# A change to a kernel

A Trainium2 kernel in raw Bass. Each change is traced through the code before it is run; then its result is given, and at the end why.

## The inputs

From the reference program:

~~~python
D_MODEL = 1024
BATCH = 1
SEQ = 256
DEPTH = 1
HEAD_DIM = 64
N_HEADS_DIL = 8
N_HEADS_MOBA = 8
N_HEADS_SELF = N_HEADS_DIL + N_HEADS_MOBA
DIL_WIDTH = N_HEADS_DIL * HEAD_DIM
MOBA_WIDTH = N_HEADS_MOBA * HEAD_DIM
MIX_WIDTH = DIL_WIDTH + MOBA_WIDTH
DILATION_PAIRS = ((128, 1), (512, 4), (2048, 16))
MOBA_BLOCK = 256
MOBA_TOPK = 3
MOBA_QCHUNK = 16
N_BUCKETS = 32
MAX_DISTANCE = 2048
N_MEM = 256
N_HEADS_MEM = 4
HEAD_DIM_MEM = D_MODEL // N_HEADS_MEM
D_FF = 2816
CONV_WIDTH = 3
EPS = 1e-6
NEG_INF = -1e30
DEPTH_2 = 2
GRID_W = 64
CTX_LEN = 256
N_Q_HEADS = 8
N_KV_HEADS = 2
GQA_GROUP = N_Q_HEADS // N_KV_HEADS
HEAD_DIM_2 = 128
ATTN_WIDTH = N_Q_HEADS * HEAD_DIM_2
KV_WIDTH = N_KV_HEADS * HEAD_DIM_2
ROPE_THETA = 10000.0
ROPE_FREQS = HEAD_DIM_2 // 4
Q_BLOCK = 128
ATTN_SCALE = 1.0 / math.sqrt(HEAD_DIM_2)
GMLP_WIDTH = D_MODEL
GMLP_GROUPS = 4
GMLP_GROUP_DIM = GMLP_WIDTH // GMLP_GROUPS
CHUNK = 128
CONV_WIDTH_2 = D_MODEL
CONV_KERNEL = 31
N_BRANCHES = 3
def setup_inputs(seed=0):
    out = dict(first_inputs(seed))
    for name, value in second_inputs(seed + 1).items():
        if name != "x":
            out[name + "_2"] = value
    return out
def setup_inputs(seed=0):
    import zlib
    import numpy as np
    out = dict(_drawn_inputs(seed))
    spreads = {}
    factors = {'g_out_dil': 4.975,
     'g_out_moba': 4.935,
     'g_cross': 8.0,
     'g_mem': 8.0,
     'g_ffn': 4.575,
     'conv_b': 6.783,
     'ctx_2': 2.95,
     'q_norm_g_2': 8.0,
     'k_norm_g_2': 8.0,
     'conv_b_2': 7.782,
     'conv_norm_b_2': 8.0}
    for name, (base, spread) in spreads.items():
        noise = np.random.default_rng([zlib.crc32(name.encode()), seed]).standard_normal(out[name].shape)
        drawn = base * np.exp(spread * noise) if base else spread * noise
        out[name] = __import__('jax').numpy.asarray(drawn.astype(out[name].dtype))
    for name, factor in factors.items():
        out[name] = (out[name] * factor).astype(out[name].dtype)
    return out
~~~

## The kernel

This version passes the check below. Parts that the changes do not touch are left out, as marked.

~~~python
import math
from contextlib import ExitStack
import numpy as np
import concourse.bass as bass
from concourse import mybir
F32 = mybir.dt.float32
F32R = mybir.dt.float32r
I32 = mybir.dt.int32
ALU = mybir.AluOpType
ACT = mybir.ActivationFunctionType
AX = mybir.AxisListType
P = 128
S = 256
D = 1024
KT = D // P
NQ = 4
NW = 512
RING, LEAD = 5, 2
# ... lines 19 to 29 left out
Q_OFF, K_OFF = 0, 1024
# ... lines 31 to 34 left out
class Step:
    def __init__(self, kind, after=None, **args):
        self.kind, self.after = kind, after or {}
        self.of = args.get("of")
        self.l, self.s, self.h, self.g = args.get("l"), args.get("s"), args.get("h"), args.get("g")
        self.c, self.j, self.half = args.get("c"), args.get("j"), args.get("half")
        self.res, self.xn, self.src, self.dst = args.get("res"), args.get("xn"), args.get("src"), args.get("dst")
        self.slot, self.own, self.out = args.get("slot"), args.get("own"), args.get("out")
        self.scale, self.shift, self.imm, self.banks = (args.get(k) for k in ("scale", "shift", "imm", "banks"))
        self.ready, self.wait, self.tab, self.tk = (args.get(k) for k in ("ready", "wait", "tab", "tk"))
        self.rq, self.rk, self.gv, self.gu = (args.get(k) for k in ("rq", "rk", "gv", "gu"))
# ... lines 46 to 51 stand in the diff
        self.evac, self.w, self.n0, self.typ = (args.get(k) for k in ("evac", "w", "n0", "typ"))
        self.k0, self.nk, self.cols, self.units, self.aux = (args.get(k) for k in ("k0", "nk", "cols", "units", "aux"))
def toeplitz_constants():
    d = np.arange(384) - (P - 1)
# ... lines 56 to 75 left out
def make_plan():
    jobs = []
    def job(evac, w, n0, typ, slot, k0=0, nk=KT, n=NW, ready=None, **args):
        units = {8: [[0, 1], [2, 3], [4, 5], [6, 7]], 6: [[0, 1], [2, 3], [4], [5]],
                 "low": [[0], [1], [2], [3]], "high": [[4], [5], [6], [7]]}[nk]
        jb = Step("job", evac=evac, w=w, n0=n0, typ=typ, slot=slot, k0=k0, nk=nk, cols=n, units=units,
                             ready=ready or {}, aux=[[], [], [], []], **args)
        jobs.append(jb)
        return jb
    def put(jb, q, kind, **args):
        p = Step(kind, **args)
        jb.aux[q].append(p)
        return p
# ... lines 89 to 92 left out
    def transposed(jb, q, src, slot, ready, scale=None, shift=None, imm=1.0, banks=(0, 1, 2, 3)):
        return put(jb, q, "T", src=src, slot=slot, scale=scale, shift=shift, imm=imm, banks=banks,
                   after={"pe": ready})
    def ada_group(*places, solo=False, early=False):
        for jb, q in places:
            jb.aux[q].insert(len(jb.aux[q]) if early else 0, Step("ada", solo=solo, early=early or solo))
# ... lines 99 to 105 stand in the diff
    j_qa.ready = u
    j_qa.first, j_qa.aux[0] = [j_qa.aux[0][:1], [], j_qa.aux[0][1:], []], []
    put(j_qa, 1, "pp_c")
    j_ka = job("cp", "w_in", 512, "W", 0, ready=u, dst=("qT", 1))
# ... lines 110 to 114 left out
    j_va.after = {"act": [("pp_cols2", None, 0, 1)]}
    j_qb = job("cp", "w_in", 1536, "W", 0, ready=u, dst=("RA", 0))
    j_qb.after = {"act": [("t_pe", t_m, 4, 4)]}
# ... lines 118 to 123 left out
    j_vm0.after = {"act": [("pn_xn", st_m, 2, 2)]}
# ... lines 125 to 128 left out
        for i, (jb, q) in enumerate(slots):
# ... lines 130 to 143 left out
        ada_group(*odd[4 * i:4 * i + 4], solo=True)
    y_ready = {0: [("yn_lo", None, 0, 1)], 2: [("yn_lo", None, 0, 2)]}
    j_oa = [job("res", "w_out", n * NW, "A", 2, nk="low", ready={0: y_ready[0]}, res="x") for n in range(2)]
# ... lines 147 to 154 stand in the diff
    j_q0 = job("cp", "w_q", 0, "W", 0, ready=quarters(t_c), dst=("qT", 0))
    j_q1 = job("cp", "w_q", 512, "W", 0, dst=("qT", 1))
    j_ma = [job("res", "w_o", n * NW, "A", 1, nk="low", res="x") for n in range(2)]
    j_mb = [job("res", "w_o", n * NW, "A", 1, nk="high", res="x") for n in range(2)]
# ... lines 159 to 171 left out
    for half, jbs in enumerate((j_ma, j_mb)):
        for jb in jbs:
            jb.ready = {2 * i: [("ma_lo", mas[2 * half + i], 1, 1)] for i in range(2)}
# ... lines 175 to 181 stand in the diff
        slot = 1 + (c // 2) % 2
        gj = job("cgate", "w_gate", c * NW, "W", 0, n=n, ready=quarters(t_f), c=c)
        uj = job("up", "w_up", c * NW, "W", 0, n=n, c=c, out=slot)
        uj.gate = gj
        return uj
    def down(k, ups, nk):
        r = {0: [("up_lo", ups[0], 1, 1)], 2: [("up_lo", ups[1], 1, 1)]}
        jbs = []
        for n in range(2):
            jbs.append(job("res", "w_down", n * NW, "A", 1 + k % 2, k0=k * KT, nk=nk, ready=r, res="x"))
        return jbs
    def mods(jb, jt, l, s):
        m = put(jb, 0, "modfin", l=l, s=s)
        put(jt, 0, "modT", of=m)
    ups = [gate_up(c) for c in range(4)]
    ups[0].gate.aux[0].append(st_f)
    ups[0].gate.aux[0].append(t_f)
    for u_ in ups[0:4]:
        ada_group(*[(jb, q) for jb in (u_.gate, u_) for q in (1, 3)])
    d0 = down(0, ups[0:2], 8)
    ups += [gate_up(c) for c in range(4, 6)]
    ada_group(*[(jb, q) for jb in d0 for q in (1, 3)])
    mods(ups[4], ups[5].gate, 0, "c")
# ... lines 205 to 212 stand in the diff
    CONV_AT = {"x": [0, 0, 1, 2, 1, 3, 3, 0, 3, 4, 5, 5, 6, 6, 6, 6], "c": [2, 2, 0, 2, 1, 3, 3, 0, 2, 4, 4, 6, 6, 5, 6, 5]}
    CONV_PE_AT = [(name, q) for name in ("gate2", "gate3", "branch2") for q in range(3)]
    def glu_jobs(l, t_h, slot, half):
        a = job("glu_a", f"win{l}", CG_OFF + half * NW, "W", slot, half=half, ready=quarters(t_h))
        return a, job("glu_g", f"win{l}", CG_OFF + D + half * NW, "W", slot, half=half, of=a)
    def mixer(l, s, t_h, slots, tab=None, kvc=None, first=None):
# ... lines 219 to 241 left out
        ba, bg, co = pair(0, "attn", a_), pair(1, "gmlp", b_), pair(2, "conv", b_)
# ... lines 243 to 254 left out
        kv.after = {"act": [("gl_o", gg0, 1, 1)]}
        rk = put(q0, 0, "rk", of=kv, s=s, tab=tab)
        q0.after = {"act": [("rk_done", rk, 1, 1)]}
        tk = put(q1, 2, "tk", of=rk, own=own)
        rq0 = put(q1, 0, "rq", of=q0, s=s, tab=tab)
        q1.after = {"act": [("rq_done", rq0, 1, 1)]}
        tq0 = put(ga1, 1, "tq", of=rq0, banks=(0, 1))
        rq1 = put(gg1, 0, "rq", of=q1, s=s, tab=tab)
        ga1.after = {"act": [("tk_pe", tk, 1, 1)]}
        gg1.after = {"act": [("rq_done", rq1, 1, 1)]}
# ... lines 265 to 286 left out
        ba[0].ready = ba[1].ready = {q: [("at_lo", at[2 * q + 1], 1, 1)] for q in range(NQ)}
# ... lines 288 to 295 left out
        ba[0].after = {"dve": [("sp_done", sp, 1, 1)]}
# ... lines 297 to 319 left out
        wo[0].ready = {q: [lo_of(t1 if q < 2 else t2, q + 1)] for q in range(NQ)}
        wo[0].after = {"dve": [("ln_lo", lo[1], 1, 1)]}
        return J, co, wo
    def ffn(l, s, host, wait, slot, qs=(0, 1, 2), jt=None):
# ... lines 324 to 330 stand in the diff
        def up2(c):
            f1.append(f10 if f10 and c == 0 else job("relu2", f"ff1{l}", c * NW, "W", i_, c=c, out=(o1, o2)[(c // 2) % 2], ready=quarters(t)))
        def dn(k):
            rr = {0: [("r2_lo", f1[2 * k], 1, 1)], 2: [("r2_lo", f1[2 * k + 1], 1, 1)]}
# ... lines 335 to 349 left out
    t_next = prenorm(d1[1], 2, d2[0], 2, 0, "c", 0, "RA", 0, [("ctx_in", None, 0, 16), ("cp_done", j_q0, 1, 1)])
# ... lines 351 to 358 left out
    t_next = prenorm(co[0], 0, wo[0], 3, 0, "x", 0, "qT", 2, [("fin_x", None, 0, 1)])
# ... lines 360 to 368 left out
    po_x = put(f10, 0, "po", res="x", wait=wo[1])
# ... lines 370 to 376 left out
    po_c = Step("po", res="c", wait=last_f2)
# ... lines 378 to 381 left out
    mods(f2[2], f2[3], 1, "x")
    t_c1 = prenorm(f2[4], 0, f2[5], 0, 1, "c", 0, "RA", 2, po=po_c)
    kvc = job("kv", "win1", K_OFF, "A", 2, ready=quarters(t_c1), own=0)
# ... lines 385 to 391 stand in the diff
    t = ffn(1, "x", f10, wo[1], 1, (0, 0, 0))
    f1, f2 = mlp_jobs(1, "x", t, (1, 0, 2), f10)
    tail = [Step("po", res="x", wait=f2[-1])]
    assert sum(p.kind == "ada" for jb in jobs for q in jb.aux for p in q) == LAYERS * 12 * NQ
    count = {}
    frees = dict(cp="cp_done", q="q_cp", kv="kv_cp", res="res_done", gelu="ge_out", glu_a="gl_a", glu_g="gl_th",
                 gate="ga_th", branch="br_out", relu2="r2_relu", acc0="ac_cp", acc="ac_add", accy="y_cp", ycp="y_cp",
                 cgate="cg_cp", up="up_mul")
    bank = {}
    def number(x, kind):
        x.n = count.get(kind, 0)
        count[kind] = x.n + 1
# ... lines 404 to 409 left out
    for jb in jobs + [None]:
        for p in ([x for q in (jb.first if jb is jobs[0] else []) + jb.aux for x in q] if jb else tail):
# ... lines 412 to 417 left out
            elif k in ("final", "gv_norm"):
                p.gb = gb_count
                gb_reader = {"final": ("fin_x", None, 0, 1), "gv_norm": ("gn_done", p, 1, 1)}[k]
            elif k == "T":
                assert 3 not in p.banks or not ad_open
# ... lines 423 to 428 stand in the diff
                    use(p, (3,), ("ad_cp", None, 0, p.n // NQ + 1))
                elif p.solo:
                    ad_adds += 1
# ... lines 432 to 501 left out
    for i, jb in enumerate(jobs):
        jb.i = i
        jb.two_back = jobs[i - 2] if i >= 2 else None
    units = [(jb, q) for jb in jobs for q in range(NQ)]
    stream = []
    for i, (jb, q) in enumerate(units):
        stream.append((jb, q))
        if i >= LEAD:
            host, host_q = units[i - LEAD]
            stream += [(p, None) for p in host.aux[host_q] if p.kind == "ada"]
    for at, (x, q) in enumerate(stream):
        if q is None:
            x.at = at
        else:
            x.at = [*x.at, at] if q else [at]
# ... lines 517 to 523 stand in the diff
mf_in mf_sum mf_pe mf_c mf_r mf_st gb_in q_cp kv_cp gqk_in rq_done rk_done tq_pe tq_cp tk_pe tk_cp
at_s at_nb at_p at_r at_pn at_tp at_pt at_pv at_hi at_lo
ge_sq ge_z ge_t ge_out gl_a gl_th gl_o gn_ss gn_done sp_pe sp_done
ln_mean ln_d ln_sq ln_vs ln_n ln_th ln_r ln_hi ln_lo ga_th br_out cv_first cv_done dg_ready dg_used dg_add ws_in ws_pe ws_cp
r2_relu r2_sq r2_hi r2_lo ac_cp ac_add y_add y_sq y_cp po_x out_st
act_step dve_step""".split()
def value(e):
    name, x, per, i = e
    return i if x is None else x.n * per + i
def build(nc, A, out):
    jobs, tail, stream = make_plan()
    with ExitStack() as ctx:
        def sb(name, shape, dt=F32):
            return ctx.enter_context(nc.sbuf_tensor(name, shape, dt))
        sem = {n: ctx.enter_context(nc.semaphore(n)) for n in SEMS}
# ... lines 539 to 541 left out
        used = [ctx.enter_context(nc.semaphore(f"unit_used{q}")) for q in range(NQ)]
# ... lines 543 to 548 left out
        res = {"x": sb("xres", [P, 2 * D]), "c": sb("cres", [P, 2 * D])}
        RA, RB = sb("RA", [P, 2 * D]), sb("RB", [P, 2 * D])
        qT = sb("qT", [P, 8 * S])
# ... lines 552 to 557 left out
        GB = sb("GB", [P, D])
# ... lines 559 to 568 left out
        st = sb("st", [P, 16, 16])
        den = sb("den", [P, 64])
        tabT = sb("tabT", [N_BUCKETS, HEADS1])
        gps = ctx.enter_context(nc.psum_tensor("gps", [P, 2, 2 * NW], F32))
        aps = ctx.enter_context(nc.psum_tensor("aps", [P, 4, NW], F32))
        mod_dram = nc.dram_tensor("mod_dram", [LAYERS, 4, 6 * D], F32)
        grow_dram = nc.dram_tensor("grow_dram", [LAYERS, 2, 2, D], F32)
        toep_dram = nc.dram_tensor("toep_dram", [HEADS1, 384], F32)
        flat = {"RA": RA, "RB": RB, "qT": qT, "Yc": Yc, "xres": res["x"], "cres": res["c"]}
        def rows(t):
            return t[:, :].rearrange("p (m d) -> p m d", m=2)
# ... lines 580 to 582 left out
        bias = kvb[:, :, :].rearrange("p a b -> p (a b)")[:, 0:2 * 4 * S].rearrange("p (g h j) -> p g h j", g=2, h=4)
# ... lines 584 to 598 left out
        def wait(eng, *events):
            for e in events:
                eng.wait_ge(sem[e[0]], value(e))
        def ev(name, x, per=1, i=1):
            return (name, x, per, i)
# ... lines 604 to 615 left out
        def tiles(ap, a):
            return ap.rearrange("p (a b) -> p a b", a=a)
# ... lines 618 to 635 left out
                        sp.wait_ge(sem["ad_used"], prev.n + 1)
# ... lines 637 to 645 left out
            sp.wait_ge(sem["out_st"], 32)
        @block.gpsimd
        def _(pool):
# ... lines 649 to 694 left out
                pool.wait_ge(sem["ad_st"], 64 * 12 * (p.l + 1))
# ... lines 696 to 731 left out
                    pool.wait_ge(sem["po_x"], 2 * p.po_before)
# ... lines 733 to 735 left out
            def ada(p):
                if p.j == NQ - 1:
                    pool.wait_ge(sem["ad_add"], p.adds) if p.solo else pool.wait_ge(sem["ad_cp"], p.n // NQ + 1)
# ... lines 739 to 741 left out
                                           stage[32 * h + v:32 * h + v + 65:64, :]).then_inc(sem["ad_st"], 16)
            stages = dict(wsT=ws_load, ada=ada, toep=toep, ba=ba, ctx_load=ctx_load, modfin=modfin, modT=mod_t, gb=gb, tab=tab)
# ... lines 744 to 749 left out
        def _(pe):
# ... lines 751 to 754 left out
            def pp_c(p):
# ... lines 756 to 773 left out
                pe.wait_ge(sem["rb_in"], 48)
                mm(aps[0:HEADS1, 3, 0:384], tabT[:], OH, start=True, stop=True).then_inc(sem["tp_pe"], 1)
            def T(p):
# ... lines 777 to 783 stand in the diff
                        t = nc.tensor.transpose(aps[:, b, i * S + m * P:i * S + m * P + P],
                                                src[:, m, (2 * b + i) * P:(2 * b + i + 1) * P], ident[:])
                    if m:
                        t.then_inc(sem["t_pe"], t_step(p, b))
            def ba(p):
                free(p)
                wait(pe, *p.ready)
# ... lines 791 to 797 left out
            def baT(p):
# ... lines 799 to 804 left out
            def baV(p):
# ... lines 806 to 815 left out
            def ada(p):
# ... lines 817 to 825 left out
                t.then_inc(sem["ad_used"], 1)
# ... lines 827 to 833 left out
            def ma(p):
# ... lines 835 to 948 left out
            stages = dict(pp_c=pp_c, pp=pp, pp2=pp2, ada=ada, toep=toep, T=T, ba=ba, baT=baT, baV=baV, ynM=yn_sum, ma=ma, maT=maT, maV=maV,
                          modT=mod_t, tq=tq, tk=tk, at=at, atT=atT, atV=atV, spatial=spatial, wsT=ws_t,
                          diag_mm=diag_mm, ln_mu=ln_mu, ln_var=ln_var)
            def unit(jb, q):
# ... lines 953 to 958 left out
                for i, k in enumerate(ks):
                    first, last = q == 0 and i == 0, q == NQ - 1 and i == len(ks) - 1
# ... lines 961 to 974 left out
                t.then_inc(used[q], 1)
# ... lines 976 to 984 left out
        def _(act):
            A_ = nc.scalar.activation
            steps = [0]
            def link(ins):
                steps[0] += 1
                ins.then_inc(sem["act_step"], 1)
                act.wait_ge(sem["act_step"], steps[0])
            def squares(src, junk, line, name):
                for m in range(2):
                    A_(junk[:, m, :], src[:, m, :], ACT.Square, accum_out=st[:, line, m:m + 1]).then_inc(sem[name], 1)
# ... lines 995 to 1004 stand in the diff
            def T(p):
                if p.scale:
                    wait(act, ("pp_cols", None, 0, 1) if p.scale[0] == "C1" else ("mf_c", None, 0, MODS[p.scale[1:3]] + 1))
                for b in p.banks:
                    wait(act, ev("t_pe", p, 4, b + 1))
                    if p.scale:
                        for i in range(2):
                            k = 2 * b + i
                            t = A_(ohi[:, p.slot, k, :], aps[:, b, i * S:(i + 1) * S], ACT.Identity,
                                   scale=column(p.scale, k), bias=column(p.shift, k) if p.shift else 0.0)
                    else:
                        t = A_(ohi[:, p.slot, 2 * b:2 * b + 2, :], tiles(bank(b), 2), ACT.Copy, scale=p.imm)
                    t.then_inc(sem["t_hi"], t_step(p, b))
            def pp_c(p):
                act.wait_ge(sem["pp_pc"], 1)
                A_(csb[:, 0, :], aps[:, 3, 0:16], ACT.Tanh, scale=0.5).then_inc(sem["pp_th"], 1)
            def ba(p):
                d0 = 16 + (p.n % 2) * 16
                for hh in range(2):
                    wait(act, ev("ba_nm", p, 2, hh + 1))
                    for m in range(2):
                        x = Pb[:, hh, 0:P] if m == 0 else Pb[:, hh, P:3 * P]
                        t = A_(x, x, ACT.Exp, bias=den[:, d0 + 2 * hh + m:d0 + 2 * hh + m + 1],
                               accum_out=den[:, d0 + 4 + 2 * hh + m:d0 + 5 + 2 * hh + m])
                    t.then_inc(sem["ba_p"], 1)
            def baT(p):
# ... lines 1031 to 1035 left out
            def baV(p):
                wait(act, ev("ba_pv", p.of))
                A_(RB[:, p.of.g * S:(p.of.g + 1) * S], aps[:, 0, 0:S], ACT.Copy).then_inc(sem["ba_y"], 1)
            def yn_squares(p):
# ... lines 1040 to 1046 left out
            def yn_hi(p):
                y = RB[:, p.half * 4 * S:(p.half + 1) * 4 * S]
                act.wait_ge(sem["yn_y"], p.half + 1)
                A_(ohi[:, p.slot, 4 * p.half:4 * p.half + 4, :], tiles(y, 4), ACT.Copy).then_inc(sem["yn_hi"], 1)
            def ma(p):
# ... lines 1052 to 1055 left out
                for m in range(2):
                    t = A_(Pb[:, m, 0:S], aps[:, 0, m * S:(m + 1) * S], ACT.Exp, scale=HD_MEM ** -0.5,
                           bias=den[:, d0 + 2 + m:d0 + 3 + m], accum_out=den[:, d0 + 4 + m:d0 + 5 + m])
# ... lines 1059 to 1106 left out
            def gv_sq(p):
                wait(act, ev("ge_out", p.gv[p.half]))
                j = slice(p.half * NW, (p.half + 1) * NW)
                for m in range(2):
                    A_(rows(RB)[:, m, j], rows(RA)[:, m, j], ACT.Square,
                       accum_out=st[:, 6, 2 * p.half + m:2 * p.half + m + 1]).then_inc(sem["gn_ss"], 1)
            def conv0(p):
                wait(act, ev("gl_o", p.job))
                for k in range(4 * p.half, 4 * p.half + 4):
                    t = A_(Yc[:, k * S:(k + 1) * S], GLP[:, k, 0:S], ACT.Identity, scale=CW[:, p.l, k:k + 1],
                           bias=C2[:, 44 * p.l + 32 + k:44 * p.l + 33 + k])
                t.then_inc(sem["cv_first"], 1)
            def diag(p):
# ... lines 1120 to 1122 left out
                for i in range(4):
                    t = A_(Pb[:, p.n % 2, i * P:(i + 1) * P], ident[:], ACT.Copy,
                           scale=CW[:, p.l, p.tap * KT + 4 + i:p.tap * KT + 5 + i])
                t.then_inc(sem["dg_ready"], 1)
            def ln_mu(p):
                wait(act, ev("ln_d", p), p.rb_free)
                A_(RB[:], Yc[:], ACT.Square).then_inc(sem["ln_sq"], 1)
            def ln_out(p):
                wait(act, ev("ln_n", p.of, 2, p.half + 1))
                half = slice(p.half * 4 * S, (p.half + 1) * 4 * S)
                for k in range(4 * p.half, 4 * p.half + 4):
                    y = Yc[:, k * S:(k + 1) * S]
                    t = A_(y, y, ACT.Identity, scale=C2[:, 44 * p.l + 16 + k:44 * p.l + 17 + k],
                           bias=C2[:, 44 * p.l + 24 + k:44 * p.l + 25 + k])
                link(t)
                A_(RB[:, half], Yc[:, half], ACT.Tanh, scale=0.5).then_inc(sem["ln_th"], 1)
                wait(act, ev("ln_r", p))
                A_(ohi[:, p.slot, 4 * p.half:4 * p.half + 4, :], tiles(RB[:, half], 4), ACT.Copy,
                   scale=0.5).then_inc(sem["ln_hi"], 1)
            def ada(p):
                if p.j == (0 if p.solo else NQ - 1):
                    act.wait_ge(sem["ad_used"], p.n + 1)
# ... lines 1145 to 1151 stand in the diff
                return p.kind in ("conv0", "diag") or p.kind == "ada" and not p.early
            def cp(jb, g):
                name, c = jb.dst
                if name == "cres":
# ... lines 1156 to 1160 left out
                t.then_inc(sem["cp_done"], 1)
            def q_rows(jb, g):
                A_(rows(RA)[:, :, jb.c * NW:(jb.c + 1) * NW], tiles(g, 2), ACT.Copy)
                A_(TT[:, 0, :], g, ACT.Square).then_inc(sem["q_cp"], 1)
            def kv_rows(jb, g):
# ... lines 1166 to 1168 left out
                A_(tiles(AB[:, 2 * S:4 * S], 2), gt[:, :, 0:S], ACT.Square).then_inc(sem["kv_cp"], 1)
            def gelu(jb, g):
                link(A_(TT[:, 0, :], g, ACT.Square))
                A_(TT[:, 0, :], TT[:, 0, :], ACT.Copy, scale=GELU_A * GELU_B, bias=GELU_A).then_inc(sem["ge_sq"], 1)
# ... lines 1173 to 1177 left out
            def glu_g(jb, g):
                A_(TT[:, 1, :], g, ACT.Tanh, scale=0.5).then_inc(sem["gl_th"], 1)
            def gate(jb, g):
                A_(AB[:] if jb.n % 2 == 0 else TT[:, 1, :], g, ACT.Tanh, scale=0.5).then_inc(sem["ga_th"], 1)
            def relu2(jb, g):
                t_ = TT[:, jb.n % 2, :]
                if jb.n:
                    act.wait_ge(sem["r2_lo"], jb.n - 1) if jb.n > 1 else None
                A_(t_, g, ACT.Relu).then_inc(sem["r2_relu"], 1)
            def relu2_hi(jb, g):
                t_ = TT[:, jb.n % 2, :]
                wait(act, ev("r2_sq", jb))
                k = (jb.c % 2) * 4
                A_(ohi[:, jb.out, k:k + 4, :], tiles(t_, 4), ACT.Copy).then_inc(sem["r2_hi"], 1)
            def acc0(jb, g):
# ... lines 1193 to 1198 stand in the diff
                if jb.po_before:
# ... lines 1200 to 1206 stand in the diff
                n = jb.cols // P
                if jb.n:
                    act.wait_ge(sem["cg_s"], jb.n)
                A_(GLP[:, 0:n, PAD2:PAD2 + S], tiles(g[:, 0:n * S], n), ACT.Copy).then_inc(sem["cg_cp"], 1)
            def cgate_tanh(jb, g):
                n = jb.cols // P
                wait(act, ev("cg_v", jb))
                A_(TT[:, 1, 0:n * S], Yc[:, 0:n * S], ACT.Tanh, scale=0.5).then_inc(sem["cg_t"], 1)
            def up(jb, g):
                n = jb.cols // P
                wait(act, ev("up_mul", jb))
                k = (jb.c % 2) * 4
                A_(ohi[:, jb.out, k:k + n, :], tiles(TT[:, 0, 0:n * S], n), ACT.Copy, scale=0.5).then_inc(sem["up_hi"], 1)
            evacs = dict(cp=cp, q=q_rows, kv=kv_rows, gelu=gelu, glu_a=glu_a, glu_g=glu_g, gate=gate, relu2=relu2, acc0=acc0,
                         ycp=ycp, accy=accy, cgate=cgate)
            second = dict(gelu=gelu_tanh, relu2=relu2_hi, cgate=cgate_tanh, up=up)
            def split(jb, q):
                at = jb.at[q]
                act.wait_ge(loaded[at % RING], 16 * (at // RING + 1))
                if jb.i:
                    act.wait_ge(used[q], jb.i)
# ... lines 1228 to 1233 left out
            for jb in jobs + [None]:
# ... lines 1235 to 1237 left out
                for q in range(NQ):
# ... lines 1239 to 1241 left out
                    if q == NQ - 1 and jb.evac in evacs:
                        act.wait_ge(used[NQ - 1], jb.i + 1)
                        wait(act, *jb.after.get("act", []))
# ... lines 1245 to 1247 left out
                    if q == NQ - 1 and jb.evac in second:
                        act.wait_ge(used[NQ - 1], jb.i + 1)
# ... lines 1250 to 1254 left out
        def _(dve):
            tt, ts, stt = nc.vector.tensor_tensor, nc.vector.tensor_scalar, nc.vector.scalar_tensor_tensor
            steps = [0]
            conv_ops = [0]
            def link(ins):
                steps[0] += 1
                ins.then_inc(sem["dve_step"], 1)
# ... lines 1262 to 1268 stand in the diff
                link(stt(y, t, 1.5, y, ALU.add, ALU.mult))
# ... lines 1270 to 1290 stand in the diff
                wait(dve, *p.after["dve"])
                dve.wait_ge(sem["fin_ss"], 2)
                w = rms(4, 2, 1.0 / D)
                dve.wait_ge(sem["gb_in"], 16 * p.gb)
# ... lines 1295 to 1297 left out
                t.then_inc(sem["fin_x"], 1)
            def po(p):
                wait(dve, p.wait.free)
# ... lines 1301 to 1307 stand in the diff
                    stt(x[:, m, :], y[:, m, :], w[:, m:m + 1], x[:, m, :], ALU.mult, ALU.add).then_inc(sem["po_x"], 1)
            def T(p):
                if p.scale:
                    wait(dve, ("pp_cols", None, 0, 1) if p.scale[0] == "C1" else ("mf_c", None, 0, MODS[p.scale[1:3]] + 1))
                for b in p.banks:
                    wait(dve, ev("t_hi", p, 4, b + 1))
# ... lines 1314 to 1328 left out
                    t.then_inc(sem["t_lo"], t_step(p, b))
            def pp_c(p):
# ... lines 1331 to 1335 left out
            def ada(p):
                if p.solo and p.j:
                    dve.wait_ge(sem["ad_used"], p.n + 1)
                    dve.wait_ge(sem["ad_cp"], p.n // NQ + 1)
                    if p.j > 1:
                        dve.wait_ge(sem["ad_add"], p.adds - 1)
                    tt(stage[:], stage[:], aps[:, 3, 0:S], ALU.add).then_inc(sem["ad_add"], 1)
# ... lines 1343 to 1355 left out
            def ba(p):
# ... lines 1357 to 1496 left out
                dve.wait_ge(sem["gb_in"], 16 * p.gb)
# ... lines 1498 to 1523 left out
            def ln_mu(p):
                wait(dve, ev("ln_mean", p))
                y = tiles(Yc[:], KT)
                tt(y, y, aps[:, 2, 0:S].unsqueeze(1).to_broadcast([P, KT, S]), ALU.subtract).then_inc(sem["ln_d"], 1)
            def ln_var(p):
# ... lines 1529 to 1532 left out
                for half in range(2):
                    y = tiles(Yc[:, half * 4 * S:(half + 1) * 4 * S], 4)
                    tt(y, y, r.unsqueeze(1).to_broadcast([P, 4, S]), ALU.mult).then_inc(sem["ln_n"], 1)
            def ln_out(p):
                half, ks = slice(p.half * 4 * S, (p.half + 1) * 4 * S), slice(4 * p.half, 4 * p.half + 4)
                wait(dve, ev("ln_th", p))
                stt(RB[:, half], RB[:, half], 1.0, Yc[:, half], ALU.add, ALU.mult).then_inc(sem["ln_r"], 1)
# ... lines 1540 to 1542 left out
            stages = dict(pn_stat=pn_stat, ada=ada, final=final, po=po, T=T, pp_c=pp_c, pp=pp, pp2=pp2, toep=toep, ba=ba, ynM=yn_scale, ynL=yn_lo, ma=ma,
                          maV=maV, modfin=modfin, modT=mod_t, rope=rope, rq=rq, rk=rk, at=at, atR=atR, atL=atL, gv_rms=gv_rms, gv_norm=gv_norm, spatial=spatial,
                          conv=conv, diag_add=diag_add, ln_mu=ln_mu, ln_var=ln_var, ln_out=ln_out)
            LATE = ("conv", "ynM", "diag_add", "rq", "rk", "gv_rms", "gv_norm", "final")
            def res_add(jb, g):
                dve.wait_ge(used[NQ - 1], jb.i + 1)
                x = rows(res[jb.res])[:, :, jb.n0:jb.n0 + NW]
                if jb.n:
                    dve.wait_ge(sem["res_done"], jb.n)
                tt(x, x, tiles(g, 2), ALU.add).then_inc(sem["res_done"], 1)
            def gelu(jb, g):
                t0 = TT[:, 0, :]
                wait(dve, ev("ge_sq", jb))
                tt(t0, t0, g, ALU.mult).then_inc(sem["ge_z"], 1)
            def gelu_out(jb, g):
                wait(dve, ev("ge_t", jb))
                stt(rows(flat[jb.dst[0]])[:, :, jb.dst[1] * NW:(jb.dst[1] + 1) * NW], tiles(TT[:, 1, :], 2), 1.0, tiles(g, 2),
# ... lines 1560 to 1564 left out
            def branch(jb, g):
                dve.wait_ge(used[NQ - 1], jb.i + 1)
                wait(dve, ev("ga_th", jb.gate))
                gt = tiles(AB[:] if jb.gate.n % 2 == 0 else TT[:, 1, :], 2)
                x = rows(RA)[:, :, jb.j * NW:(jb.j + 1) * NW]
                if jb.first:
                    stt(x, gt, 1.0, tiles(g, 2), ALU.add, ALU.mult).then_inc(sem["br_out"], 1)
                else:
                    link(stt(tiles(TT[:, 0, :], 2), gt, 1.0, tiles(g, 2), ALU.add, ALU.mult))
                    dve.wait_ge(sem["br_out"], jb.n)
                    tt(x, x, tiles(TT[:, 0, :], 2), ALU.add).then_inc(sem["br_out"], 1)
            def relu2(jb, g):
                t_ = TT[:, jb.n % 2, :]
                wait(dve, ev("r2_relu", jb))
                tt(t_, t_, t_, ALU.mult).then_inc(sem["r2_sq"], 1)
            def relu2_lo(jb, g):
                t_ = TT[:, jb.n % 2, :]
                wait(dve, ev("r2_hi", jb), ev("r2_sq", jb))
                k = (jb.c % 2) * 4
                tt(olo[:, jb.out, k:k + 4, :], tiles(t_, 4), f32(ohi[:, jb.out, k:k + 4, :]), ALU.subtract).then_inc(sem["r2_lo"], 1)
            def acc(jb, g):
                dve.wait_ge(used[NQ - 1], jb.i + 1)
                wait(dve, ("ac_cp", jb.first_of, 1, 1))
                if jb.n:
# ... lines 1589 to 1611 stand in the diff
                wait(dve, ev("cg_cp", jb))
                for tap in (2, 1, 0):
                    for i in range(n):
                        k = 4 * jb.c + i
# ... lines 1616 to 1623 left out
                t.then_inc(sem["cg_v"], 1)
            def cgate_silu(jb, g):
                n = jb.cols // P
                wait(dve, ev("cg_t", jb), ev("cg_v", jb))
                stt(AB[:, 0:n * S], TT[:, 1, 0:n * S], 1.0, Yc[:, 0:n * S], ALU.add, ALU.mult).then_inc(sem["cg_s"], 1)
            def up(jb, g):
                n = jb.cols // P
                dve.wait_ge(used[NQ - 1], jb.i + 1)
                wait(dve, ev("cg_s", jb.gate))
                t0 = TT[:, 0, 0:n * S]
                tt(t0, AB[:, 0:n * S], g[:, 0:n * S], ALU.mult).then_inc(sem["up_mul"], 1)
            def up_lo(jb, g):
                n = jb.cols // P
                t0 = TT[:, 0, 0:n * S]
                wait(dve, ev("up_hi", jb), ev("up_mul", jb))
                k = (jb.c % 2) * 4
                stt(olo[:, jb.out, k:k + n, :], tiles(t0, n), 0.5, f32(ohi[:, jb.out, k:k + n, :]), ALU.mult,
                    ALU.subtract).then_inc(sem["up_lo"], 1)
            evacs = dict(res=res_add, gelu=gelu, branch=branch, relu2=relu2, acc=acc, accy=accy, ycp=ycp, cgate=cgate, up=up)
            second = dict(gelu=gelu_out, relu2=relu2_lo, cgate=cgate_silu, up=up_lo, glu_g=glu_g)
            def split(jb, q):
                dve.wait_ge(hi_done[q], jb.i + 1)
                tt(part(wlo, jb, q), raw_part(jb, q), f32(part(whi, jb, q)), ALU.subtract).then_inc(lo_done[q], 1)
# ... lines 1647 to 1652 left out
            for jb in jobs + [None]:
                if jb is None:
                    po(tail[0])
                    break
                nxt = jobs[jb.i + 1] if jb.i + 1 < len(jobs) else None
                for q in range(NQ):
                    for p in jb.aux[q]:
                        if p.kind in stages and p.kind not in LATE and not (p.kind == "po" and p in p.wait.then):
                            stages[p.kind](p)
                    if q == NQ - 1 and jb.evac in evacs:
                        wait(dve, *jb.after.get("dve", []))
                        evacs[jb.evac](jb, psum_job(jb))
                    if nxt:
                        split(nxt, q)
                    if q == NQ - 1 and jb.evac in second:
                        second[jb.evac](jb, psum_job(jb))
                    for p in jb.aux[q]:
# ... lines 1670 to 1676 left out
def views(t):
    A = {k: t[k] for k in ("rel_bias", "g_final", "onehot", "mask", "cos2", "sinpm")}
# ... lines 1679 to 1703 left out
~~~

## The check

Each version is built for the chip and then run in the instruction-level simulator with its race detector on. The run must end, and the outputs must be finite and agree with the reference within bounds. A version can fail by a data race, a semaphore race, a deadlock, NaN or inf, wrong values, a read of memory that it has not written, or a refusal by the build. The simulator fills memory that was never written with NaN and refuses most reads of bytes that still belong to an earlier tile.

## Change 1, to the kernel above

~~~diff
--- before.py
+++ after.py
@@ -46,6 +46,7 @@
         self.job, self.taps, self.rb_free = (args.get(k) for k in ("job", "taps", "rb_free"))
         self.tap, self.last = args.get("tap"), args.get("last")
         self.po = args.get("po")
+        self.share, self.early_half = args.get("share"), args.get("early_half")
         self.solo, self.early = args.get("solo"), args.get("early")
         self.then = []
         self.gate, self.first = args.get("gate"), args.get("first")
@@ -99,7 +100,7 @@
     def every(jbs, step=1):
         return [(jb, q) for jb in jbs for q in range(0, NQ, step)]
     j_qa = job("cp", "w_in", 0, "W", 0, dst=("qT", 0))
-    st_x = put(j_qa, 0, "pn_stat", res="x", xn="RB", after={"act": [("x_in", None, 0, 16)], "dve": [("x_in", None, 0, 16)]})
+    st_x = put(j_qa, 0, "pn_stat", res="x", xn="RB", share=True, after={"act": [("x_in", None, 0, 16)], "dve": [("x_in", None, 0, 16)]})
     put(j_qa, 0, "pp")
     t_x = transposed(j_qa, 0, "RB", 0, [("pn_xn", st_x, 2, 2)], scale=("C1", 0))
     u = quarters(t_x)
@@ -147,8 +148,10 @@
     j_ob = [job("res", "w_out", n * NW, "A", 2, nk="high", ready={0: y_ready[2]}, res="x") for n in range(2)]
     j_vm1 = job("cp", "w_kv", 1536, "A", 1, ready=um, dst=("cres", 1))
     ada_group(*[(jb, 1) for jb in j_oa + j_ob])
+    def half_squares(jb, wait_job):
+        return put(jb, 1, "pn_half", after={"act": [("res_done", wait_job, 1, 1)]})
     def cross_norm(col, jb, wait_job):
-        st = put(jb, 0, "pn_stat", res="x", xn="RB",
+        st = put(jb, 0, "pn_stat", res="x", xn="RB", share=True, early_half=half_squares(wait_job, j_ob[0]),
                  after={"act": [("res_done", wait_job, 1, 1)], "dve": []})
         return transposed(jb, 2, "RB", 0, [("pn_xn", st, 2, 2)], scale=("C1", col))
     t_c = cross_norm(24, j_vm1, j_ob[1])
@@ -175,7 +178,7 @@
     ada_group(*every([j_q0, j_q1], 2))
     ada_group(*[(jb, 1) for jb in j_ma + j_mb])
     put(j_mb[0], 2, "ctx_load", after={"pool": [("ma_pv", mas[3], 1, 1)]})
-    st_f = Step("pn_stat", res="x", xn="RB", after={"act": [("res_done", j_mb[1], 1, 1)], "dve": []})
+    st_f = Step("pn_stat", res="x", xn="RB", share=True, early_half=half_squares(j_mb[1], j_mb[0]), after={"act": [("res_done", j_mb[1], 1, 1)], "dve": []})
     t_f = Step("T", src="RB", slot=0, scale=("C1", 32), shift=None, imm=1.0, banks=(0, 1, 2, 3), after={"pe": [("pn_xn", st_f, 2, 2)]})
     def gate_up(c):
         n = min(NW, FF1 - c * NW)
@@ -205,8 +208,8 @@
     d1 = down(1, ups[2:4], 8)
     mods(d1[0], d1[1], 0, "x")
     d2 = down(2, ups[4:6], 6)
-    def prenorm(jb, q, jt, qt, l, s, which, xn, slot, wait=(), po=None):
-        st = put(jb, q, "pn_stat", res=s, xn=xn, after={"act": wait, "dve": wait}, po=po)
+    def prenorm(jb, q, jt, qt, l, s, which, xn, slot, wait=(), po=None, share=False):
+        st = put(jb, q, "pn_stat", res=s, xn=xn, after={"act": wait, "dve": wait}, po=po, share=share)
         return transposed(jt, qt, xn, slot, [("pn_xn", st, 2, 2)], scale=("gs", l, s, which), shift=("sh", l, s, which))
     CONV_NAMES = ["kv", "q0", "q1", "ga1", "gg1", "gv0", "gv1", "gu0", "gu1", "gate0", "gate1", "branch0", "branch1", "gate2",
                   "gate3", "branch2"]
@@ -324,7 +327,7 @@
         po = put(host, qs[0], "po", res=s, wait=wait)
         wait.then.append(po)
         put(host, qs[0], "gb", src=("grow", l, s, 1))
-        return prenorm(host, qs[1], jt or host, qs[2], l, s, 1, "RB", slot, po=po)
+        return prenorm(host, qs[1], jt or host, qs[2], l, s, 1, "RB", slot, po=po, share=True)
     def mlp_jobs(l, s, t, slots, f10=None):
         i_, o1, o2 = slots
         f1, f2 = [], []
@@ -385,7 +388,7 @@
     tab = put(f2[6], 0, "tab", l=1, s="x")
     po = put(kvc, 0, "po", res="x", wait=f2[-1])
     f2[-1].then.append(po)
-    t_next = prenorm(kvc, 1, kvc, 3, 1, "x", 0, "RB", 1, po=po)
+    t_next = prenorm(kvc, 1, kvc, 3, 1, "x", 0, "RB", 1, po=po, share=True)
     J, _, wo = mixer(1, "x", t_next, (1, 0, 2), tab, kvc)
     J["ga0"].aux[0].insert(0, kvc.aux[3].pop())
     f10 = job("relu2", "ff11", 0, "W", 1, c=0, out=0)
@@ -423,6 +426,8 @@
                 p.bank_free = {b: bank[b] for b in p.banks if b in bank}
                 for b in p.banks:
                     bank[b] = ("t_lo", p, 4, b + 1)
+            elif k == "pn_stat":
+                p.shares = count["shares"] = count.get("shares", 0) + bool(p.share)
             elif k == "ada":
                 p.l, p.c, p.j = p.n // (NQ * 12), p.n // NQ % 12, p.n % NQ
                 if p.j == 0:
@@ -517,7 +522,7 @@
     return jobs, tail, stream
 SEMS = """x_in m_in ctx_in pr_in pr_in2 c_in rb_in cst_in ident_ready ones_ready
 pp_pc pp_th pp_c4 pp_pe pp_cols pp_pe2 pp_cols2 tp_pe tp_r tp_st bias_in0 bias_in1
-pn_ss pn_xn t_pe t_hi t_lo
+pn_ss pn_r pn_xn pn_xa t_pe t_hi t_lo
 ba_s ba_sb ba_nm ba_p ba_pn ba_tp ba_pt ba_pv ba_y yn_sq yn_ss yn_ms yn_y yn_hi yn_lo
 ma_s ma_nm ma_p ma_pn ma_tp ma_pt ma_pv ma_hi ma_lo
 cp_done res_done cg_cp cg_v cg_t cg_s up_mul up_hi up_lo ad_used ad_cp ad_add ad_st fin_ss fin_x
@@ -777,7 +782,10 @@
                 src = rows(flat[p.src])
                 for b, m in [(b, m) for b in p.banks for m in range(2)]:
                     for name, x, per, i in p.after["pe"]:
-                        wait(pe, ev(name, x, 2, m + 1) if name == "pn_xn" else ev(name, x, per, i))
+                        if name == "pn_xn" and x.share and m:
+                            pe.wait_ge(sem["pn_xa"], x.shares)
+                        else:
+                            wait(pe, ev(name, x, 2, m + 1) if name == "pn_xn" else ev(name, x, per, i))
                     if m == 0 and b in p.bank_free:
                         wait(pe, p.bank_free[b])
                     for i in range(2):
@@ -995,10 +1003,19 @@
             def pn_stat(p):
                 wait(act, *p.after["act"])
                 x, junk = rows(res[p.res]), rows(flat[p.xn])
+                j = slice(NW, D) if p.early_half else slice(0, D)
                 for m in range(2):
                     if p.po:
                         wait(act, ev("po_x", p.po, 2, m + 1))
-                    A_(junk[:, m, :], x[:, m, :], ACT.Square, accum_out=st[:, p.n % 2, m:m + 1]).then_inc(sem["pn_ss"], 1)
+                    A_(junk[:, m, j], x[:, m, j], ACT.Square, accum_out=st[:, p.n % 2, m:m + 1]).then_inc(sem["pn_ss"], 1)
+                if p.share:
+                    act.wait_ge(sem["pn_r"], p.shares)
+                    A_(junk[:, 1, :], x[:, 1, :], ACT.Identity, scale=st[:, 7 + p.n % 2, 1:2], bias=0.0).then_inc(sem["pn_xa"], 1)
+            def pn_half(p):
+                wait(act, *p.after["act"])
+                x, junk = rows(res["x"]), rows(RB)
+                for m in range(2):
+                    A_(junk[:, m, 0:NW], x[:, m, 0:NW], ACT.Square, accum_out=st[:, 14, 2 * (p.n % 2) + m:2 * (p.n % 2) + m + 1])
             def final(p):
                 wait(act, *p.after["act"])
                 squares(rows(res["x"]), rows(RB), 4, "fin_ss")
@@ -1145,7 +1162,7 @@
                     if p.n >= NQ:
                         act.wait_ge(sem["ad_st"], 64 * (p.n // NQ))
                     A_(stage[:], aps[:, 3, 0:S], ACT.Copy).then_inc(sem["ad_cp"], 1)
-            stages = dict(pn_stat=pn_stat, ada=ada, final=final, T=T, pp_c=pp_c, ba=ba, baT=baT, baV=baV, ynS=yn_squares, ynL=yn_hi, ma=ma,
+            stages = dict(pn_stat=pn_stat, pn_half=pn_half, ada=ada, final=final, T=T, pp_c=pp_c, ba=ba, baT=baT, baV=baV, ynS=yn_squares, ynL=yn_hi, ma=ma,
                           maT=maT, maV=maV, wsT=wsT_, tq=tq, tk=tk, atE=atE, atS=atS, atT=atT, atH=atH, gv_sq=gv_sq,
                           conv0=conv0, diag=diag, ln_mu=ln_mu, ln_out=ln_out)
             def late(p):
@@ -1193,6 +1210,8 @@
                 A_(rows(RB)[:, :, jb.j * NW:(jb.j + 1) * NW], tiles(g, 2), ACT.Copy).then_inc(sem["ac_cp"], 1)
             def sum_squares(jb, src):
                 for m in range(2):
+                    if jb.evac == "accy":
+                        act.wait_ge(sem["y_add"], 2 * jb.n + m + 1)
                     A_(Pb[:, m, :], src[:, m, :], ACT.Square,
                        accum_out=st[:, 5, 2 * jb.j + m:2 * jb.j + m + 1]).then_inc(sem["y_sq"], 1)
             def ycp(jb, g):
@@ -1200,7 +1219,6 @@
                     act.wait_ge(sem["po_x"], 2 * jb.po_before)
                 sum_squares(jb, tiles(g, 2))
             def accy(jb, g):
-                act.wait_ge(sem["y_add"], jb.n + 1)
                 act.wait_ge(sem["po_x"], 2 * jb.po_before)
                 sum_squares(jb, rows(RB)[:, :, jb.j * NW:(jb.j + 1) * NW])
             def cgate(jb, g):
@@ -1262,7 +1280,7 @@
                 dve.wait_ge(sem["dve_step"], steps[0])
             def f32(x):
                 return x.bitcast(F32)
-            def rsqrt(y, x, t, out=None):
+            def rsqrt(y, x, t, out=None, ready=None):
                 link(ts(y.bitcast(I32), x.bitcast(I32), -0.5, MAGIC, ALU.mult, ALU.add))
                 link(tt(t, y, y, ALU.mult))
                 link(stt(t, t, -0.5, x, ALU.mult, ALU.mult))
@@ -1270,21 +1288,32 @@
                 link(tt(t, y, y, ALU.mult))
                 link(tt(t, t, x, ALU.mult))
                 link(stt(t, t, -10.0 / 3.0, t, ALU.add, ALU.mult))
-                link(stt(y if out is None else out, t, 5.0, y, ALU.add, ALU.mult))
-            def rms(line, n, scale, out_scale=1.0, out=None):
+                last = stt(y if out is None else out, t, 5.0, y, ALU.add, ALU.mult)
+                if ready:
+                    last.then_inc(sem["pn_r"], 1)
+                    dve.wait_ge(sem["pn_r"], ready)
+                else:
+                    link(last)
+            def rms(line, n, scale, out_scale=1.0, out=None, ready=None):
                 a = st[:, line, 0:n]
                 w = st[:, 7 + line, :]
                 k = CUBIC / out_scale ** 2
                 link(ts(a, a, scale * k, EPS * k, ALU.mult, ALU.add))
-                rsqrt(w[:, 0:n], a, w[:, 8:8 + n], out)
+                rsqrt(w[:, 0:n], a, w[:, 8:8 + n], out, ready)
                 return w
             def pn_stat(p):
                 wait(dve, *p.after["dve"])
                 if p.po:
                     wait(dve, ev("po_x", p.po, 2, 2))
                 wait(dve, ev("pn_ss", p, 2, 2))
-                w = rms(p.n % 2, 2, 1.0 / D)
+                if p.early_half:
+                    e = 2 * (p.early_half.n % 2)
+                    link(tt(st[:, p.n % 2, 0:2], st[:, p.n % 2, 0:2], st[:, 14, e:e + 2], ALU.add))
+                w = rms(p.n % 2, 2, 1.0 / D, ready=p.shares if p.share else None)
                 x, y = rows(res[p.res]), rows(flat[p.xn])
+                if p.share:
+                    ts(y[:, 0, :], x[:, 0, :], w[:, 0:1], None, ALU.mult).then_inc(sem["pn_xn"], 2)
+                    return
                 for m in range(2):
                     ts(y[:, m, :], x[:, m, :], w[:, m:m + 1], None, ALU.mult).then_inc(sem["pn_xn"], 1)
             def final(p):
@@ -1301,7 +1330,7 @@
                 dve.wait_ge(sem["y_sq"], 4 * (p.n + 1))
                 link(tt(st[:, 5, 0:2], st[:, 5, 0:2], st[:, 5, 2:4], ALU.add))
                 w = rms(5, 2, 1.0 / D)
-                x, y = rows(res[p.res]), rows(RB)
+                x, y = rows(res[p.res]), rows(flat[gained(p.wait)])
                 if p.n and p.res == "x":
                     dve.wait_ge(sem["po_x"], 2 * p.n)
                 for m in range(2):
@@ -1589,23 +1618,26 @@
                     dve.wait_ge(sem["ac_add"], jb.n)
                 y = rows(RB)[:, :, jb.j * NW:(jb.j + 1) * NW]
                 tt(y, y, tiles(g, 2), ALU.add).then_inc(sem["ac_add"], 1)
+            def gained(jb):
+                return "RB" if jb.evac == "ycp" else "qT"
             def gain(jb, src):
                 j = slice(jb.j * NW, (jb.j + 1) * NW)
                 dve.wait_ge(sem["gb_in"], 16 * jb.gb)
                 for m in range(2):
-                    dve.wait_ge(sem["y_sq"], 2 * jb.y + m + 1)
-                    t = tt(rows(RB)[:, m, j], src[:, m, :], GB[:, j], ALU.mult)
+                    t = tt(rows(flat[gained(jb)])[:, m, j], src[:, m, :], GB[:, j], ALU.mult)
                 t.then_inc(sem["y_cp"], 1)
                 for p in jb.then:
                     po(p)
             def ycp(jb, g):
+                dve.wait_ge(used[NQ - 1], jb.i + 1)
                 gain(jb, tiles(g, 2))
             def accy(jb, g):
                 dve.wait_ge(used[NQ - 1], jb.i + 1)
                 y = rows(RB)[:, :, jb.j * NW:(jb.j + 1) * NW]
                 wait(dve, ("ac_add", jb.before, 1, 1))
-                tt(y, y, tiles(g, 2), ALU.add).then_inc(sem["y_add"], 1)
-                dve.wait_ge(sem["y_add"], jb.n + 1)
+                for m in range(2):
+                    tt(y[:, m, :], y[:, m, :], tiles(g, 2)[:, m, :], ALU.add).then_inc(sem["y_add"], 1)
+                dve.wait_ge(sem["y_add"], 2 * (jb.n + 1))
                 gain(jb, y)
             def cgate(jb, g):
                 n = jb.cols // P
~~~

### Trace

**Step 1. Hunks.**
- `Step`: new fields `share`, `early_half`.
- `j_qa`, `cross_norm`, `st_f`, `ffn` and the layer-1 `kvc` prenorm set `share=True`. Two of them also get a `pn_half` job on `j_ob[1]` and `j_mb[1]`.
- Numbering: `p.shares` counts shared norms.
- Semaphores: `pn_r` and `pn_xa` are added.
- PE `T`: row block 1 waits `pn_xa` for shared norms.
- ACT `pn_stat`: half-width squares when early, then an Identity write of `junk[:, 1, :]`; new `pn_half` writes RB and `st[:, 14]`.
- ACT `sum_squares`/`accy`: the `y_add` wait becomes one per row block.
- DVE `rsqrt`/`rms`/`pn_stat`: `pn_r`, an add of halves, one `ts` that increments by 2.
- DVE `po`, `gain`, `ycp`, `accy`: destination `gained` (RB or qT), `y_sq` wait removed, `y_add` doubled.

**Step 2. Counts of the shared norm.** First shared norm: `st_x`, shares 1. ACT squares give `pn_ss` 1, 2. DVE waits for 2, runs `rms(..., ready=1)`, and the last `stt` raises `pn_r` to 1. DVE and ACT both wait for 1. ACT raises `pn_xa` to 1, while DVE adds 2 to `pn_xn`. PE waits `pn_xn >= 2n+1` for m = 0, and `x.shares` on `pn_xa` for m = 1. An unshared norm in between bumps `pn_xn` by 1+1 and leaves `shares` unchanged, so a middle trip still matches. Each semaphore has one incrementing engine. `x` in the PE loop is the `pn_stat` step, so `x.share` exists. Other waits on `pn_xn` outside `T`: `j_vm0.after` names `st_m`, which no hunk makes shared.

**Step 3. Is an increment of 2 legal on a compute instruction?** The Trainium skill's overview says compute semaphores step by 1. The passing code already passes `t_step(p, b)` to `then_inc`, and a `T` of fewer than four banks must still total four, but the body of `t_step` is left out. A small doubt remains there.

**Step 4. Ordering of the ACT write.** `junk[:, 1, :]` was written by ACT's own squares; DVE waited `pn_ss` for both before `pn_r`, so the overwrite is ordered. DVE writes only `y[:, 0, :]`. The scale `st[:, 7 + p.n % 2, 1:2]` is `w[:, 1:2]` of line `p.n % 2`, written before `pn_r`. It is next written by norm n+2, after that norm's `pn_ss`, which ACT issues later in its strict FIFO. Could DVE write `x[:, 1, :]` before ACT has read it? A following `res_add` waits on `used`, raised by PE after its transposes, which waited `pn_xa`. The `po` updates come after matmuls in the same chain. Closed.

**Step 5. Does ACT blocking on `pn_r` make a cycle?** Before its `pn_stat`, DVE finishes work of earlier positions. `split(nxt, q)` there needs ACT's split at the same earlier position. DVE's solo `ada` needs `ad_cp`, and solo steps are early on ACT. ACT had already waited for `po_x`, so DVE's `po` precedes. The start loops for `j_qa.first` (around lines 1228 and 1647) are left out; if DVE split unit 0 before its `pn_stat` while ACT did the reverse, a cycle would appear, but nothing printed shows that.

**Step 6. `pn_half`.** On `j_ob[1]`, quarter 1, ACT waits `res_done` of `j_ob[0]`, whose columns are 0:512; `j_ob[1]` changes 512:1024. RB then: `j_ob` needs `("yn_lo", None, 0, 2)`, so the yn reads of RB are finished. On `j_mb[1]` the wait is `j_mb[0]`, and the earlier transposes of RB precede its matmuls. Sums land in `st[:, 14, 0:2]` and `[2:4]`. `pn_half` increments nothing; DVE reads line 14 after `pn_ss` from later ACT instructions, and the ACT queue is FIFO. The passing `T` likewise increments only on the last of two activations. The printed users of `st` are lines 0, 1, 4, 5, 6 and their `7 + line`; other lines are unseen. The add is linked before `rms` reads it.

**Step 7. `accy`.** DVE raises `y_add` per row block: job 0 gives 1, 2; job 1 gives 3, 4. ACT waits `2 * jb.n + m + 1`, DVE `2 * (jb.n + 1)`. Exact. `gain` formerly wrote over RB while ACT squared it, hence the `y_sq` wait. It now writes qT, so both engines only read RB. Later, `po` waits `y_sq >= 4 * (p.n + 1)`, and reads `flat[gained(p.wait)]`, which is qT for `accy` and RB for `ycp`; `wait(dve, p.wait.free)` covers the writes. qT is [P, 2048], the same as two rows of 1024. Is qT idle during `f2`? The printed users are the attention queries, the keys that `j_ka` copies there and the layer-0 x prenorm, all consumed before; the order of lines 351 to 378 is left out.

**Step 8. `ycp`, without `y_sq`.** The added `dve.wait_ge(used[NQ - 1], jb.i + 1)` orders DVE's read after PE. Does PE overwrite `g` while ACT still squares it, since the free event is `y_cp` alone? Job i+2 reuses the buffer; its `whi` split is issued by ACT after job i's evacuation, and PE needs that split, so ACT's read is done. That closes through ACT's FIFO. RB's former readers: `wo[0].after` waits `ln_lo` on DVE.

**Step 9. Bank conflict in `ycp`.** `g` is 1024 floats, two banks, one per m. ACT `sum_squares` reads bank 0 and DVE `gain` reads bank 0 with nothing between them now. The Trainium skill's PSUM page says colliding reads of ACT and DVE on one bank and quadrant also raise the error on silicon. The removed `y_sq` wait kept each bank to one reader. The check, however, is a simulator race detector; two reads leave no value undetermined, and whether it counts read against read as a conflict is not shown.

**Step 10. Legality.** Identity with pointer scale and `bias=0.0` matches the form in `T`. `ts`, `tt` and `stt` take at most one PSUM tensor input. `gained` is a closure called only after its definition.

**Step 11. Weighing.** Counts, destinations and orders close. The riskiest new access is the unordered double read of PSUM in `ycp`; its write hazard is closed by ACT's split of job i+2. If the forecast fails, a bank conflict is the first candidate, then an unseen start order. A pass is forecast.

Verdict before the run: it passes the check (chance of passing: 66 in 100).

### Result

The version failed with a data race.

~~~text
PsumBankConflict: PSUM bank conflict (core 0): DVE READ(gps) and the earlier Activation READ(gps) both use PSUM bank 2, partitions 0-31, and nothing orders them: the earlier instruction is Activation instruction #597 and engine DVE is only synchronized with Activation instructions through #596.
Prior Instruction I-16755 : ACT Activation wait:S[unit_used3]>=62 out=[dt.float32@Pb_set:[[1024, 128], [1, 512]], dt.float32@st_set+80:[[256, 128], [1, 1]]] in=[dt.float32@gps_set+1024:[[2048, 128], [1, 512]], 0, 1, 0] func=ActivationFunctionType.Square  update:S[y_sq]++1
Current Instruction I-20842 : DVE TensorTensor wait:S[gb_in]>=48 out=[dt.float32@RB_set:[[2048, 128], [1, 512]]] in=[dt.float32@gps_set+1024:[[2048, 128], [1, 512]], dt.float32@GB_set:[[1024, 128], [1, 512]]] op=AluOpType.mult 
~~~

## Trying a fix

Step 9 found it. In `ycp`, `I-16755` is the `sum_squares` read of `gps` bank 2 (Activation #597), and `I-20842` is the multiply in `gain`. DVE is ordered only through #596. The removed `y_sq` wait must return for `ycp`, once per row block; `accy` squares RB.

~~~diff
--- before.py
+++ after.py
@@ -1625,4 +1625,6 @@
                 dve.wait_ge(sem["gb_in"], 16 * jb.gb)
                 for m in range(2):
+                    if jb.evac == "ycp":
+                        dve.wait_ge(sem["y_sq"], 2 * jb.y + m + 1)
                     t = tt(rows(flat[gained(jb)])[:, m, j], src[:, m, :], GB[:, j], ALU.mult)
                 t.then_inc(sem["y_cp"], 1)
~~~

For `m = 0` DVE waits for the first square and for `m = 1` for the second, so each `gps` bank passes from ACT to DVE. The count `2 * jb.y + m + 1` is the one the passing kernel used, and ACT's squares need nothing from this `gain`, so no cycle appears. `accy` keeps its shared reads of RB. The remaining risk is a hidden fault later in the run, chiefly the new writes of qT by `accy`, whose earlier readers are partly in left-out lines. Chance of passing: 73 in 100.

The patched version passed the check.

The pass confirms that ordering each DVE read behind ACT's square of that half removes the conflict; the patched version was not run on a chip. The patch cures the fault. The cause's "must return" is too strong, since any order between the two reads of a bank would do. In `ycp` the two engines no longer read one bank unordered, though ACT may still square the second half while DVE multiplies the first; `accy` keeps its overlap on RB. The restored wait makes the `used` wait in `ycp` redundant but harmless.

## Why change 1 failed

The deciding rule is in the Trainium skill's PSUM page: a ScalarE read together with a VectorE read on one bank and quadrant raises `PSUM_COLLISION`, and colliding readers mostly get wrong data. Before the change, `dve.wait_ge(sem["y_sq"], 2 * jb.y + m + 1)` protected these lines. A chip would raise that error and could read wrong data if the reads overlap in time (not run).

The trace in hindsight. Step 9 found the pair, the removed wait and the PSUM page's rule, then set the finding aside: "two reads leave no value undetermined". That leaned towards a checker that objects only to value hazards, although the step said that its treatment of two reads was not shown. The page it cited contradicts the premise, because reads against reads return wrong data on silicon. Step 11 did rank this as the riskiest access and the first candidate, but its claim that "orders close" was false while this pair stood unordered, and it still forecast a pass.

Step 7's remark that both engines "only read RB" is harmless for `accy`, since RB is in SBUF; the same reasoning does not carry over to PSUM in `ycp`. Step 8 closed the later PE write, but not this pair of reads.

Step 3's doubt about `then_inc(sem["pn_xn"], 2)` drew no complaint: the patched version keeps that line and passes.

To carry over. When a change removes a semaphore wait between ScalarE and VectorE, check whether both can then access one PSUM bank and quadrant unordered: the Trainium skill's PSUM page counts two overlapping reads as a collision too, so the absence of a write does not make the pair safe.
